# A change to a kernel

A Trainium2 kernel in raw Bass. Each change is traced through the code before it is run; then its result is given, and at the end why.

## The reference

~~~python
import jax
import jax.numpy as jnp
from jax import lax
import numpy as np
D_MODEL = 1024
BATCH = 1
SEQ = 1024
DEPTH = 1
HEAD_DIM = 64
N_HEADS = D_MODEL // HEAD_DIM
N_HEADS_SB = N_HEADS // 2
N_HEADS_DIL = N_HEADS - N_HEADS_SB
D_SB = N_HEADS_SB * HEAD_DIM
D_DIL = N_HEADS_DIL * HEAD_DIM
D_IN = 3 * D_SB + 3 * D_DIL
D_FF = 2816
DILATED_PATTERNS = ((128, 1), (512, 4), (2048, 16))
BLOCK = 128
ROPE_THETA = 10000.0
RMS_EPS = 1e-6
HALF_STEP = 0.5
kernel_name = 'hybrid_stickbreak_dilated_macaron'
def rmsnorm(x, gain):
    xf = x.astype(jnp.float32)
    y = xf * lax.rsqrt(jnp.mean(xf * xf, axis=-1, keepdims=True) + RMS_EPS)
    return (y * gain.astype(jnp.float32)).astype(x.dtype)
def swiglu(x, w_gate, w_up, w_down):
    return (jax.nn.silu(x @ w_gate) * (x @ w_up)) @ w_down
def rotary(t, positions):
    half = t.shape[-1] // 2
    inv_freq = ROPE_THETA ** (-jnp.arange(half, dtype=jnp.float32) / half)
    ang = positions.astype(jnp.float32)[:, None] * inv_freq[None, :]
    cos, sin = jnp.cos(ang), jnp.sin(ang)
    tf = t.astype(jnp.float32)
    t1, t2 = tf[..., :half], tf[..., half:]
    return jnp.concatenate([t1 * cos - t2 * sin, t2 * cos + t1 * sin], axis=-1).astype(t.dtype)
def split_heads(t, n_heads):
    b, s, _ = t.shape
    return t.reshape(b, s, n_heads, HEAD_DIM).transpose(0, 2, 1, 3)
def merge_heads(t):
    b, h, s, d = t.shape
    return t.transpose(0, 2, 1, 3).reshape(b, s, h * d)
def stick_breaking_attention(q, k, v):
    b, h, s, d = q.shape
    nb = s // BLOCK
    scale = d ** -0.5
    qb = q.reshape(b, h, nb, BLOCK, d).transpose(2, 0, 1, 3, 4)
    key_pos = jnp.arange(s)
    def one_block(args):
        q_blk, blk = args
        q_pos = blk * BLOCK + jnp.arange(BLOCK)
        z = jnp.einsum('bhqd,bhkd->bhqk', q_blk, k, preferred_element_type=jnp.float32) * scale
        mask = key_pos[None, :] < q_pos[:, None]
        log_beta = jax.nn.log_sigmoid(z)
        log_stay = jnp.where(mask, jax.nn.log_sigmoid(-z), 0.0)
        later = lax.cumsum(log_stay, axis=3, reverse=True) - log_stay
        weights = jnp.where(mask, jnp.exp(log_beta + later), 0.0)
        return jnp.einsum('bhqk,bhkd->bhqd', weights.astype(v.dtype), v)
    out = lax.map(one_block, (qb, jnp.arange(nb)))
    return out.transpose(1, 2, 0, 3, 4).reshape(b, h, s, d)
def _dilated_pattern(q, k, v, window, dilation):
    b, h, s, d = q.shape
    span = window // dilation
    n_comp = s // dilation
    nb = n_comp // BLOCK
    def to_blocks(t):
        t = t.reshape(b, h, n_comp, dilation, d).transpose(0, 1, 3, 2, 4)
        return t.reshape(b, h, dilation, nb, BLOCK, d)
    def with_previous(t):
        prev = jnp.pad(t, ((0, 0), (0, 0), (0, 0), (1, 0), (0, 0), (0, 0)))[:, :, :, :-1]
        return jnp.concatenate([prev, t], axis=4)
    qb = to_blocks(q)
    kb = with_previous(to_blocks(k))
    vb = with_previous(to_blocks(v))
    z = jnp.einsum('bhcnqd,bhcnkd->bhcnqk', qb, kb, preferred_element_type=jnp.float32) * (d ** -0.5)
    q_idx = jnp.arange(BLOCK)[:, None] + BLOCK
    k_idx = jnp.arange(2 * BLOCK)[None, :]
    dist = q_idx - k_idx
    band = (dist >= 0) & (dist <= span)
    has_prev = (jnp.arange(nb) > 0)[:, None, None] | (k_idx >= BLOCK)[None]
    valid = band[None] & has_prev
    z = jnp.where(valid, z, -jnp.inf)
    m = jnp.max(z, axis=-1, keepdims=True)
    p = jnp.exp(z - m)
    denom = jnp.sum(p, axis=-1, keepdims=True)
    o = jnp.einsum('bhcnqk,bhcnkd->bhcnqd', p, vb.astype(jnp.float32)) / denom
    lse = m + jnp.log(denom)
    def from_blocks(t):
        e = t.shape[-1]
        t = t.reshape(b, h, dilation, n_comp, e).transpose(0, 1, 3, 2, 4)
        return t.reshape(b, h, s, e)
    return from_blocks(o), from_blocks(lse)
def dilated_mixture_attention(q, k, v):
    s = q.shape[2]
    outs, lses = [], []
    for window, dilation in DILATED_PATTERNS:
        unit = BLOCK * dilation
        s_pad = -(-s // unit) * unit
        pad = ((0, 0), (0, 0), (0, s_pad - s), (0, 0))
        o, lse = _dilated_pattern(jnp.pad(q, pad), jnp.pad(k, pad), jnp.pad(v, pad), window, dilation)
        outs.append(o[:, :, :s])
        lses.append(lse[:, :, :s])
    alpha = jax.nn.softmax(jnp.stack(lses), axis=0)
    return jnp.sum(alpha * jnp.stack(outs), axis=0).astype(q.dtype)
def token_mixer(h, w_in, sb_out_norm, dil_out_norm, w_out):
    seq = h.shape[1]
    proj = h @ w_in
    cuts = [D_SB, 2 * D_SB, 3 * D_SB, 3 * D_SB + D_DIL, 3 * D_SB + 2 * D_DIL]
    q_sb, k_sb, v_sb, q_dl, k_dl, v_dl = jnp.split(proj, cuts, axis=-1)
    positions = jnp.arange(seq)
    o_sb = stick_breaking_attention(split_heads(q_sb, N_HEADS_SB), split_heads(k_sb, N_HEADS_SB),
                                    split_heads(v_sb, N_HEADS_SB))
    o_dl = dilated_mixture_attention(rotary(split_heads(q_dl, N_HEADS_DIL), positions),
                                     rotary(split_heads(k_dl, N_HEADS_DIL), positions),
                                     split_heads(v_dl, N_HEADS_DIL))
    merged = jnp.concatenate([rmsnorm(merge_heads(o_sb), sb_out_norm),
                              rmsnorm(merge_heads(o_dl), dil_out_norm)], axis=-1)
    return merged @ w_out
def setup_inputs(seed: int = 0) -> dict:
    key = jax.random.key(seed)
    ks = jax.random.split(key, 16)
    def normal(k, shape, scale):
        return jax.random.normal(k, shape, jnp.float32) * scale
    def gain(k, shape):
        return 1.0 + 0.02 * jax.random.normal(k, shape, jnp.float32)
    dm, df = D_MODEL ** -0.5, D_FF ** -0.5
    return {
        'x': normal(ks[0], (BATCH, SEQ, D_MODEL), 1.0),
        'ffn1_norm': gain(ks[1], (DEPTH, D_MODEL)),
        'ffn1_w_gate': normal(ks[2], (DEPTH, D_MODEL, D_FF), dm),
        'ffn1_w_up': normal(ks[3], (DEPTH, D_MODEL, D_FF), dm),
        'ffn1_w_down': normal(ks[4], (DEPTH, D_FF, D_MODEL), df),
        'mix_norm': gain(ks[5], (DEPTH, D_MODEL)),
        'w_in': normal(ks[6], (DEPTH, D_MODEL, D_IN), dm),
        'sb_out_norm': gain(ks[7], (DEPTH, D_SB)),
        'dil_out_norm': gain(ks[8], (DEPTH, D_DIL)),
        'w_out': normal(ks[9], (DEPTH, D_MODEL, D_MODEL), dm),
        'ffn2_norm': gain(ks[10], (DEPTH, D_MODEL)),
        'ffn2_w_gate': normal(ks[11], (DEPTH, D_MODEL, D_FF), dm),
        'ffn2_w_up': normal(ks[12], (DEPTH, D_MODEL, D_FF), dm),
        'ffn2_w_down': normal(ks[13], (DEPTH, D_FF, D_MODEL), df),
        'final_norm': gain(ks[14], (D_MODEL,)),
    }
def reference(x, ffn1_norm, ffn1_w_gate, ffn1_w_up, ffn1_w_down, mix_norm, w_in, sb_out_norm,
              dil_out_norm, w_out, ffn2_norm, ffn2_w_gate, ffn2_w_up, ffn2_w_down, final_norm):
    for layer in range(DEPTH):
        x = x + HALF_STEP * swiglu(rmsnorm(x, ffn1_norm[layer]), ffn1_w_gate[layer],
                                   ffn1_w_up[layer], ffn1_w_down[layer])
        x = x + token_mixer(rmsnorm(x, mix_norm[layer]), w_in[layer], sb_out_norm[layer],
                            dil_out_norm[layer], w_out[layer])
        x = x + HALF_STEP * swiglu(rmsnorm(x, ffn2_norm[layer]), ffn2_w_gate[layer],
                                   ffn2_w_up[layer], ffn2_w_down[layer])
    return rmsnorm(x, final_norm)
_drawn_inputs = setup_inputs
def setup_inputs(seed=0):
    import zlib
    import numpy as np
    out = dict(_drawn_inputs(seed))
    spreads = {}
    factors = {'ffn1_norm': 5.052,
     'sb_out_norm': 5.703,
     'dil_out_norm': 5.956,
     'ffn2_norm': 8.0,
     'final_norm': 2.873}
    for name, (base, spread) in spreads.items():
        noise = np.random.default_rng([zlib.crc32(name.encode()), seed]).standard_normal(out[name].shape)
        drawn = base * np.exp(spread * noise) if base else spread * noise
        out[name] = jnp.asarray(drawn.astype(out[name].dtype))
    for name, factor in factors.items():
        out[name] = (out[name] * factor).astype(out[name].dtype)
    return out
~~~

## The kernel

This version passes the check below. Parts that the changes do not touch are left out, as marked.

~~~python
from contextlib import ExitStack
import numpy as np
import concourse.bass as bass
from concourse import mybir
F32 = mybir.dt.float32
F32R = mybir.dt.float32r
ALU = mybir.AluOpType
ACT = mybir.ActivationFunctionType
P = 128
SEQ = 1024
D = 1024
DFF = 2816
HEAD = 64
HALF = 512
# ... lines 15 to 18 left out
PAIRS = 4
# ... lines 20 to 32 left out
def norm_scalar(act, s, b, x_loaded):
    for half in range(2):
# ... lines 35 to 43 left out
        act.activation(b.root[:, 4 * half:4 * half + 4], b.sumsq[:, 4 * half:4 * half + 4], ACT.Sqrt,
                       scale=1.0 / D, bias=b.eps[:, 0:1]).then_inc(s.root, 1)
# ... lines 46 to 49 left out
def norm_vector(dve, s, b):
    for half in range(2):
# ... lines 52 to 58 left out
        for j in range(KT):
            dve.wait_ge(s.hi, KT * half + j + 1)
            dve.scalar_tensor_tensor(out=b.xn_lo[:, j, half * HALF:(half + 1) * HALF], in0=b.ps[:, j, :],
                                     scalar=b.gain[:, j:j + 1],
                                     in1=b.xn_hi[:, j, half * HALF:(half + 1) * HALF].bitcast(F32),
                                     op0=ALU.mult, op1=ALU.subtract).then_inc(s.lo, 1)
def norm_tensor(pe, s, b):
    for half in range(2):
# ... lines 67 to 77 left out
def ffn_block(nc, b, sem, tag, w_gate, w_up, w_down, x_dram, x_loaded_from, x_store, final):
    with ExitStack() as ctx:
        def sb(name, shape, dt=F32):
            return ctx.enter_context(nc.sbuf_tensor(f"{tag}_{name}", shape, dt))
# ... lines 82 to 155 left out
        def _(act):
# ... lines 157 to 163 left out
            def split_down(c):
                act.wait_ge(y_ready, 16 * c + 1)
                act.wait_ge(down_loaded, 16 * (c + 1))
                for t in range(CH):
                    act.activation(down_hi[:, t, :], down_raw[:, t, :], ACT.Copy).then_inc(down_hi_done, 1)
            def chunk(c, k, first=False, last=False):
                if not first:
                    split_down(c - 1)
                for t in range(CH):
                    for half in range(2):
# ... lines 174 to 178 left out
                        act.activation(gate_act[half], b.ps[:, half, :], ACT.Silu).then_inc(silu_done, 1)
                        act.wait_ge(h_done, n + 1)
                        act.activation(h_hi[k][:, t, cols], h_full[half], ACT.Copy).then_inc(h_hi_done, 1)
# ... lines 182 to 204 left out
        def _(dve):
            def split_columns(c, t):
                dve.wait_ge(gate_hi_done, CH * c + t + 1)
                dve.tensor_tensor(gate_lo[t][:, :, :], gate_raw[:, :, t * P:(t + 1) * P],
                                  gate_hi[t][:, :, :].bitcast(F32), ALU.subtract).then_inc(gate_split, 1)
                dve.wait_ge(up_hi_done, CH * c + t + 1)
                dve.tensor_tensor(up_lo[t][:, :, :], up_raw[:, :, t * P:(t + 1) * P],
                                  up_hi[t][:, :, :].bitcast(F32), ALU.subtract).then_inc(up_split, 1)
            def split_down(c):
                for t in range(CH):
                    dve.wait_ge(down_hi_done, CH * c + t + 1)
                    dve.tensor_tensor(down_lo[:, t, :], down_raw[:, t, :], down_hi[:, t, :].bitcast(F32),
                                      ALU.subtract).then_inc(down_split, 1)
# ... lines 218 to 226 left out
            def chunk(c, k, first=False, last=False):
                if not first:
                    split_down(c - 1)
                for t in range(CH):
                    for half in range(2):
# ... lines 232 to 240 left out
                        dve.tensor_tensor(h_lo[k][:, t, cols], h_full[half], h_hi[k][:, t, cols].bitcast(F32),
                                          ALU.subtract).then_inc(h_split, 1)
# ... lines 243 to 268 left out
        def _(pe):
            def product(bank, hi, lo, half):
                cols = slice(half * HALF, (half + 1) * HALF)
                for k in range(KT):
                    pe.matmul(b.ps[:, bank, :], hi[:, k, :], b.xn_hi[:, k, cols], start=(k == 0), stop=False)
                    pe.matmul(b.ps[:, bank, :], hi[:, k, :], b.xn_lo[:, k, cols], start=False, stop=False)
                    last = pe.matmul(b.ps[:, bank, :], lo[:, k, :], b.xn_hi[:, k, cols], start=False,
# ... lines 276 to 288 left out
            def down_products(c, k):
                pe.wait_ge(h_split, 2 * CH * (c + 1))
                pe.wait_ge(down_split, CH * (c + 1))
                for t in range(TT):
                    for half in range(2):
                        g = 2 * t + half
                        pe.wait_ge(y_added, 16 * c + g + 1)
                        tok, cols = slice(t * P, (t + 1) * P), slice(half * HALF, (half + 1) * HALF)
                        for f in range(CH):
                            out = b.ps[:, BANK_Y + g % 4, :]
# ... lines 299 to 317 left out
            chunk(NCH - 1, (NCH - 1) % 2)
            down_products(NCH - 1, (NCH - 1) % 2)
STEPS = 8
# ... lines 321 to 337 stand in the diff
def mixer_norm_block(nc, b, sem):
    with ExitStack() as ctx:
        b.scaled = ctx.enter_context(nc.sbuf_tensor("mix_scaled", [P, 4, D], F32))
# ... lines 341 to 351 left out
def heads_block(nc, b, sem, w_in, ident, neg_mask, log_count, cos, sin, o_dram):
    with ExitStack() as ctx:
        def sb(name, shape, dt=F32):
            return ctx.enter_context(nc.sbuf_tensor(f"heads_{name}", shape, dt))
# ... lines 356 to 358 left out
        qk_hi = [[sb(f"{n}_hi{kind}", [P, SEQ], F32R) for n in "qk"] for kind in range(2)]
        qk_lo = [[sb(f"{n}_lo{kind}", [P, SEQ], F32R) for n in "qk"] for kind in range(2)]
        v_both = [sb(f"v_both{kind}", [P, TT, 2, P], F32R) for kind in range(2)]
        o_low = sb("o_low", [HEAD, QG])
        v_turned = sb("v_feature_major", [P, HALF])
# ... lines 364 to 370 left out
        rot_in, rot_swap, rot_out = sb("rot_in", [P, HALF]), sb("rot_swap", [P, HALF]), sb("rot_out", [P, HALF])
# ... lines 372 to 378 left out
        proj_ready, proj_free = sem("proj_ready"), sem("proj_free")
        sb_hi_done = sem("sb_qk_hi_done")
        rot_swapped, rot_cos, rot_sin, rot_sum = (sem(f"rot_{n}") for n in ("swapped", "cos", "sin", "sum"))
        rot_hi_done, rot_split = sem("rot_hi_done"), sem("rot_split")
# ... lines 383 to 387 left out
        turned, turn_hi_done, turn_split = sem("turned"), sem("turn_hi_done"), sem("turn_split")
# ... lines 389 to 391 left out
        BANK_PV, BANK_TURN, BANK_PROJ = 4, 5, 7
        z = [b.ps[:, 2 * a:2 * a + 2, :].rearrange("p a c -> p (a c)") for a in range(2)]
# ... lines 394 to 396 left out
        def run(it, kind):
            return 2 * it + kind
        @block.sync
        def _(sp):
            def load_weights(it, kind, piece):
                n = 3 * kind + piece
                slot = n % 2
                first = address(sp, (6 * it + n) * P)
                sp.wait_ge(w_split, 2 + 6 * it + n - 1)
                sp.dma_start(w_raw[slot][:, :, :], w_in[bass.ds(first, P), :].rearrange(
                    "p (k c) -> p k c", k=KT)).then_inc(w_loaded[slot], 16)
            def store_head(it, kind, head):
                rows = slice(head * HEAD, (head + 1) * HEAD)
                first = address(sp, kind * GROUP + it * P + head * HEAD)
                sp.wait_ge(o_copied, 1 + STEPS * run(it, kind) + 4 * head + 4)
                sp.dma_start(o_dram[bass.ds(first, HEAD), :], o_stage[rows, :]
                             ).then_inc(o_stored[head], 16)
            def one_run(it, kind, project=True, more=True):
# ... lines 415 to 435 stand in the diff
                one_run(it, SB_KIND)
                one_run(it, DIL_KIND)
            one_run(PAIRS - 1, SB_KIND, more=False)
            one_run(PAIRS - 1, DIL_KIND, project=False, more=False)
# ... lines 440 to 442 left out
        def _(pool):
            def products(it, s):
                for a in range(2):
                    nk = P * (2 * (s % 4) + a + 1)
                    beta = weight[s % 2][a][:, SEQ - nk:SEQ]
                    pool.wait_ge(products_ready, 2 * STEPS * it + 2 * s + a + 1)
                    pool.tensor_tensor(beta, beta, stay[s % 2][a][:, SEQ - nk + 1:SEQ + 1], ALU.mult
# ... lines 450 to 456 stand in the diff
                                   ALU.mult).then_inc(rot_cos, 1)
            def step(it, kind, s, project=True, last=False):
                it1, kind1 = pair_of(it, kind, 1)
                if s < STEPS - 1:
                    if kind == SB_KIND:
# ... lines 462 to 468 stand in the diff
                    step(it, kind, s, project, last)
            pool.wait_ge(tables_ready, 1)
            products(0, 0)
            with pool.Fori(0, PAIRS - 1) as it:
                one_run(it, SB_KIND)
                one_run(it, DIL_KIND)
            one_run(PAIRS - 1, SB_KIND)
            one_run(PAIRS - 1, DIL_KIND, project=False, last=True)
        @block.scalar
        def _(act):
            def split_weights(it, kind, piece):
# ... lines 480 to 487 stand in the diff
                nk = P * (2 * (s % 4) + a + 1)
                keys = slice(SEQ - nk, SEQ)
                act.wait_ge(z_ready, 1 + 2 * STEPS * run(it, SB_KIND) + 2 * s + a + 1)
                if not (isinstance(it, int) and it == 0 and s == 0):
                    act.wait_ge(turned, stage_free(it, SB_KIND, s))
# ... lines 493 to 495 left out
            def exponentials(it, s, a):
# ... lines 497 to 499 left out
                act.wait_ge(dil_negmax, 2 * STEPS * it + 2 * s + a + 1)
                act.activation(weight[s % 2][a][:, keys], weight[s % 2][a][:, keys], ACT.Exp, scale=SCALE,
                               bias=neg_max[:, c:c + 1], accum_out=row_sum[:, c:c + 1]).then_inc(dil_exp, 1)
            def elementwise(it, kind, s, a):
                if kind == SB_KIND:
                    gates(it, s, a)
# ... lines 506 to 512 stand in the diff
                act.wait_ge(turned, n + 1)
                for dst, cols in turn_parts(wt_hi, s, j):
                    last = act.activation(dst, b.ps[:, bank, cols], ACT.Copy)
                last.then_inc(turn_hi_done, 1)
            def v_hi_part(it, kind, half, n, bank):
                act.wait_ge(turned, n + 1)
                act.activation(v_both[kind][:, 4 * half:4 * half + 4, :, 0:HEAD],
                               b.ps[:, bank, :].rearrange("p (t h c) -> p t h c", h=2, c=HEAD), ACT.Copy
                               ).then_inc(turn_hi_done, 1)
            def projected(it, kind, j):
                piece, half = PRODUCTS[j]
                cols = slice(half * HALF, (half + 1) * HALF)
                act.wait_ge(proj_ready, 1 + HALVES * run(it, kind) + j + 1)
# ... lines 526 to 535 stand in the diff
                        for part in range(2):
                            src = head * HEAD + part * 32
                            dst = head * HEAD + (1 - part) * 32
                            act.dma_start(rot_swap[dst:dst + 32, :], rot_in[src:src + 32, :]
# ... lines 540 to 547 stand in the diff
                act.activation(o_low[:, :], b.ps[HEAD:P, BANK_PV, 0:QG], ACT.Copy).then_inc(o_low_done, 1)
            def step(it, kind, s, project=True, last=False):
                it1, kind1 = pair_of(it, kind, 1)
                it2, kind2 = pair_of(it, kind, 2)
                nit, nkind, ns = (it, kind, s + 1) if s < STEPS - 1 else (it1, kind1, 0)
                ahead = not (last and s == STEPS - 1)
                if ahead:
# ... lines 555 to 577 stand in the diff
                    values_low(it, kind, s)
# ... lines 579 to 594 stand in the diff
                one_run(it, SB_KIND)
                one_run(it, DIL_KIND)
            one_run(PAIRS - 1, SB_KIND)
            one_run(PAIRS - 1, DIL_KIND, project=False, last=True)
        @block.vector
        def _(dve):
            def split_weights(it, kind, piece):
                n = 3 * kind + piece
                slot = n % 2
                dve.wait_ge(w_hi_done, 6 * it + n + 1)
                dve.tensor_tensor(w_lo[slot][:, :, :], w_raw[slot][:, :, :], w_hi[slot][:, :, :].bitcast(F32),
                                  ALU.subtract).then_inc(w_split, 1)
            def scan(it, s, a):
                nk = P * (2 * (s % 4) + a + 1)
                dve.wait_ge(gates_ready, 2 * STEPS * it + 2 * s + a + 1)
                back = stay[s % 2][a][:, SEQ - nk:SEQ][:, ::-1]
                dve.tensor_tensor_scan(back, back, back, 1.0, ALU.mult, ALU.min).then_inc(products_ready, 1)
            def masked_max(it, s, a):
# ... lines 613 to 616 left out
                dve.wait_ge(z_ready, 1 + 2 * STEPS * run(it, DIL_KIND) + 2 * s + a + 1)
                dve.wait_ge(turned, stage_free(it, DIL_KIND, s))
# ... lines 619 to 622 left out
                dve.wait_ge(dil_max, 2 * STEPS * it + 2 * s + a + 1)
                dve.tensor_scalar(neg_max[:, c:c + 1], row_max[:, c:c + 1], -SCALE, None, ALU.mult
                                  ).then_inc(dil_negmax, 1)
            def normalize(it, s, a):
# ... lines 627 to 629 left out
                n = 2 * STEPS * it + 2 * s + a + 1
# ... lines 631 to 634 left out
                                  ALU.mult).then_inc(dil_weights, 1)
            def elementwise(it, kind, s, a):
                if kind == SB_KIND:
                    scan(it, s, a)
# ... lines 639 to 645 stand in the diff
                    last = dve.tensor_tensor(dst, b.ps[:, bank, cols], hi.bitcast(F32), ALU.subtract)
                last.then_inc(turn_split, 1)
            def v_lo_part(it, kind, half, n, bank):
                dve.wait_ge(turn_hi_done, n + 1)
                part = slice(4 * half, 4 * half + 4)
                dve.tensor_tensor(v_both[kind][:, part, :, HEAD:P],
                                  b.ps[:, bank, :].rearrange("p (t h c) -> p t h c", h=2, c=HEAD),
                                  v_both[kind][:, part, :, 0:HEAD].bitcast(F32), ALU.subtract
                                  ).then_inc(turn_split, 1)
            def values_out(it, kind, s):
                head, g = s // 4, s % 4
                rows = slice(head * HEAD, (head + 1) * HEAD)
                if g == 0:
                    dve.wait_ge(o_stored[head], 16 * (run(it, kind) + 1))
                dve.wait_ge(o_low_done, STEPS * run(it, kind) + s + 1)
                dve.tensor_tensor(o_stage[rows, g * QG:(g + 1) * QG], b.ps[0:HEAD, BANK_PV, 0:QG], o_low[:, :],
                                  ALU.add).then_inc(o_copied, 1)
# ... lines 663 to 676 stand in the diff
                dve.wait_ge(rot_cos, n + 1)
                dve.tensor_tensor(rot_out[:, :], rot_out[:, :], rot_swap[:, :], ALU.add).then_inc(rot_sum, 1)
# ... lines 679 to 687 stand in the diff
                it2, kind2 = pair_of(it, kind, 2)
# ... lines 689 to 713 stand in the diff
                    rotate(*rot)
                if ahead and nkind == DIL_KIND:
                    normalize(nit, ns, 1)
# ... lines 717 to 724 stand in the diff
            def one_run(it, kind, project=True, last=False):
                for s in range(STEPS):
                    step(it, kind, s, project, last)
            dve.wait_ge(tables_loaded, 16 * 4)
            dve.tensor_copy(neg_r[:, :], neg_f[:, :])
            dve.tensor_copy(ident_r[:, :], b.ident[:, :])
            for s in range(2):
# ... lines 732 to 748 stand in the diff
                one_run(it, SB_KIND)
                one_run(it, DIL_KIND)
            one_run(PAIRS - 1, SB_KIND)
            one_run(PAIRS - 1, DIL_KIND, project=False, last=True)
        @block.tensor
        def _(pe):
            def project(it, kind, u0, u1):
                for u in range(u0, u1):
                    j, k = u // KT, u % KT
                    piece, half = PRODUCTS[j]
                    n = 3 * kind + piece
                    hi, lo = w_hi[n % 2], w_lo[n % 2]
                    cols = slice(half * HALF, (half + 1) * HALF)
                    out = b.ps[:, BANK_PROJ, :]
                    if k == 0:
                        pe.wait_ge(w_split, 2 + 6 * it + n + 1)
                        pe.wait_ge(proj_free, 1 + HALVES * run(it, kind) + j)
# ... lines 766 to 770 left out
            def scores(it, kind, s):
                head, g = s // 4, s % 4
                rows = slice(head * HEAD, (head + 1) * HEAD)
# ... lines 774 to 782 stand in the diff
                    if s > 0 or kind == DIL_KIND:
                        before = (it, kind, s - 1) if s > 0 else (it, SB_KIND, STEPS - 1)
                        if before[1] == SB_KIND:
                            pe.wait_ge(gates_ready, 2 * STEPS * before[0] + 2 * before[2] + a + 1)
                        else:
                            pe.wait_ge(dil_max, 2 * STEPS * before[0] + 2 * before[2] + a + 1)
                    elif not (isinstance(it, int) and it == 0):
                        pe.wait_ge(dil_max, 2 * STEPS * it - 2 + a + 1)
                    qt = slice(i * P, (i + 1) * P)
                    for c0 in range(0, nk, HALF):
                        c1 = min(nk, c0 + HALF)
                        out = z[a][:, c0:c1]
                        pe.matmul(out, q_hi[rows, qt], k_hi[rows, c0:c1], start=True, stop=False)
                        if kind == SB_KIND and c1 == nk:
# ... lines 797 to 800 left out
            def turn_weights(it, kind, s, j, v_turn):
                g = s % 4
                n = turn_index(s, j, v_turn)
                if j == 0:
                    if kind == SB_KIND:
# ... lines 806 to 812 stand in the diff
                        if key > i:
                            continue
                        col = SEQ - P * (i + 1) + key * P
                        c = (2 * kk + a) * P
                        last = pe.transpose(b.ps[:, BANK_TURN + n % 2, c:c + P],
# ... lines 818 to 824 stand in the diff
                    last = pe.transpose(b.ps[:, bank, t * P:(t + 1) * P], v_turned[:, t * P:(t + 1) * P],
                                        b.ident[:, :])
# ... lines 827 to 833 stand in the diff
                    end = k == 2 * g + 1
                    cols = slice(P, QG) if end else slice(0, QG)
                    out, v = b.ps[:, BANK_PV, cols], v_both[kind][:, k, head, :]
                    pe.matmul(out, v, wt_hi[:, k, cols], start=(k == 0), stop=False)
# ... lines 838 to 840 left out
            def step(it, kind, s, proj=True, last=False):
                it1, kind1 = pair_of(it, kind, 1)
                nit, nkind, ns = (it, kind, s + 1) if s < STEPS - 1 else (it1, kind1, 0)
                if not (last and s == STEPS - 1):
# ... lines 845 to 853 stand in the diff
                    turn_weights(it, kind, s, j, proj)
                    if j > 0:
                        weighted_values(it, kind, s, j - 1, proj)
                if proj:
                    project(it1, kind1, *units_between(s, s % 4 + 1))
                if s == STEPS - 1:
                    weighted_values(it, kind, s, s % 4, proj)
            def one_run(it, kind, proj=True, last=False):
                for s in range(STEPS):
                    step(it, kind, s, proj, last)
            pe.sem_inc(proj_free, 1)
            pe.sem_inc(proj_ready, 1)
            pe.sem_inc(pv_ready, 1)
            pe.sem_inc(o_copied, 1)
            pe.sem_inc(rot_split, 1)
            pe.sem_inc(z_ready, 1)
# ... lines 870 to 877 stand in the diff
                one_run(it, DIL_KIND)
            one_run(PAIRS - 1, SB_KIND)
            one_run(PAIRS - 1, DIL_KIND, proj=False, last=True)
def stage_free(it, kind, s):
    v_turn = not (isinstance(it, int) and it == PAIRS - 1 and kind == DIL_KIND)
    if s < 2:
# ... lines 884 to 890 stand in the diff
    if j < s % 4:
        return [(dst[:, 2 * j:2 * j + 2, :], slice(0, 2 * QG))]
    return [(dst[:, 2 * j, :], slice(0, QG)), (dst[:, 2 * j + 1, P:QG], slice(QG + P, 2 * QG))]
def output_block(nc, b, sem, o_dram, x_dram, w_out, group_gain):
    with ExitStack() as ctx:
        def sb(name, shape, dt=F32):
            return ctx.enter_context(nc.sbuf_tensor(f"out_{name}", shape, dt))
        o_raw = [sb(f"o_raw{i}", [P, SEQ]) for i in range(3)]
        o_sq = [sb(f"o_sq{i}", [P, SEQ]) for i in range(2)]
        w_raw = [sb(f"w_raw{i}", [P, D]) for i in range(3)]
        w_hi, w_lo = sb("w_hi", [P, KT, D], F32R), sb("w_lo", [P, KT, D], F32R)
# ... lines 902 to 925 left out
        def _(act):
            for f in range(KT):
                act.wait_ge(o_loaded[f % 3], 16 * (f // 3 + 1))
                act.activation(b.xn_hi[:, f, :], o_raw[f % 3][:, :], ACT.Copy, scale=group_gain[:, f:f + 1]
# ... lines 930 to 934 left out
                act.activation(w_hi[:, f, :], w_raw[f % 3][:, :], ACT.Copy).then_inc(w_hi_done, 1)
            act.wait_ge(sums_ready, KT)
            act.activation(root[:, :], b.ps[:, BANK_SUM, 0:2 * TT], ACT.Sqrt, scale=1.0 / GROUP,
                           bias=b.eps[:, 0:1]).then_inc(root_done, 1)
        @block.vector
        def _(dve):
            dve.memset(ones[:, :], 1.0).then_inc(ones_set, 1)
            for f in range(KT):
                dve.wait_ge(o_hi_done, f + 1)
                dve.scalar_tensor_tensor(out=b.xn_lo[:, f, :], in0=o_raw[f % 3][:, :],
                                         scalar=group_gain[:, f:f + 1], in1=b.xn_hi[:, f, :].bitcast(F32),
                                         op0=ALU.mult, op1=ALU.subtract).then_inc(o_split, 1)
                dve.wait_ge(w_hi_done, f + 1)
                dve.tensor_tensor(w_lo[:, f, :], w_raw[f % 3][:, :], w_hi[:, f, :].bitcast(F32), ALU.subtract
# ... lines 949 to 952 left out
            for t in range(TT):
                dve.wait_ge(x_loaded[t], 16)
                for half in range(2):
                    g = 2 * t + half
                    cols = slice(half * HALF, (half + 1) * HALF)
# ... lines 958 to 998 left out
    half = HEAD // 2
# ... lines 1000 to 1012 left out
def build(nc, a, out):
    x_dram = nc.dram_tensor("x_between", [SEQ, D], F32, kind="Internal").ap()
    o_dram = nc.dram_tensor("o_between", [D, SEQ], F32, kind="Internal").ap()
    with ExitStack() as ctx:
        def sem(name):
            return ctx.enter_context(nc.semaphore(name))
        def sb(name, shape, dt=F32):
            return ctx.enter_context(nc.sbuf_tensor(name, shape, dt))
        b = Buffers()
        b.ps = ctx.enter_context(nc.psum_tensor("banks", [P, 8, HALF], F32))
# ... lines 1023 to 1037 left out
        with nc.sbuf_tensor("x_first", [P, TT, D], F32) as x_first:
# ... lines 1039 to 1044 left out
        heads_block(nc, b, sem, a["w_in"], None, a["neg_c"], a["log_count_c"], a["cos_c"], a["sin_c"], o_dram)
        with (nc.sbuf_tensor("x_second", [P, TT, D], F32) as x_second,
              nc.sbuf_tensor("final_gain_sb", [P, D], F32) as final_gain):
# ... lines 1048 to 1051 left out
            with nc.Block() as block:
                @block.sync
                def _(sp):
                    sp.dma_start(b.final_gain[:, :], a["final_norm"].to_broadcast([P, D])).then_inc(loaded, 16)
                    sp.wait_ge(loaded, 16 * 6)
            ffn_block(nc, b, sem, "ffn2", a["ffn2_w_gate"], a["ffn2_w_up"], a["ffn2_w_down"], None, None, out, True)
def kernel(**inputs):
    import concourse.bacc as bacc
    from concourse.bass_utils import run_bass_kernel_spmd as run
    nc = bacc.Bacc("TRN2", target_bir_lowering=False, num_devices=1, dynamic_dma_scratch_size=1024)
    def feature_tiles(v):
        return np.ascontiguousarray(v.reshape(-1, P).T)
    def column_blocks(w, width):
        return w.reshape(KT, P, -1, width).transpose(2, 1, 0, 3).reshape(-1, KT * width)
    i = {k: np.asarray(v) for k, v in inputs.items()}
    arrays = {
        "x": i["x"].reshape(SEQ, D),
# ... lines 1069 to 1072 left out
        "final_norm": i["final_norm"].reshape(1, D),
        **constants(),
    }
    for name in ("ffn1_w_down", "w_out", "ffn2_w_down"):
        arrays[name] = i[name][0]
# ... lines 1078 to 1084 stand in the diff
    build(nc, a, out)
    r = run(nc, [arrays], core_ids=[0])
    return r.results[0]["out_dram"].reshape(1, SEQ, D)
~~~

## The check

Each version is built for the chip and then run in the instruction-level simulator with its race detector on. The run must end, and the outputs must be finite and agree with the reference within bounds. A version can fail by a data race, a semaphore race, a deadlock, NaN or inf, wrong values, a read of memory that it has not written, or a refusal by the build. The simulator fills memory that was never written with NaN and refuses most reads of bytes that still belong to an earlier tile. The race detector takes semaphore waits and drains, with what follows from them, as order. Queue order serves between TensorE's matmuls and transposes, except in the row-tile case below; on another engine it does not order a compute instruction's write after an earlier compute instruction's read, whatever the distance. It also counts as data races, when nothing orders them, two engines on one PSUM bank and 32-partition quadrant, reads included; two matmuls from different row tiles of one tiling mode into one bank and quadrant; and two Pool instructions in which different Q7 cores both read or both write the same 16 partitions, the cores being counted from each operand's start partition. A wait on an engine's compute instruction covers its earlier compute instructions. Most reads of SBUF or PSUM bytes last written under another tensor's name are refused, padding included.

## Change 1, to the kernel above

~~~diff
--- before.py
+++ after.py
@@ -321,17 +321,20 @@
 QG = 256
 SB_KIND, DIL_KIND = 0, 1
 HALVES = 6
-V, Q, K = 0, 1, 2
-PRODUCTS = ((V, 0), (V, 1), (Q, 0), (K, 0), (Q, 1), (K, 1))
+Q, K, V = 0, 1, 2
+PRODUCTS = ((Q, 0), (K, 0), (Q, 1), (K, 1), (V, 0), (V, 1))
+ROTATED = 4
 UNITS = ((2, 2), (1, 2, 1), (2, 2, 2, 2), (1, 2, 2, 2, 1), (4, 4), (1, 2, 1), (1, 1, 1, 1), (1, 1, 1, 2, 3))
 ENDS = {1: 0, 2: 1, 3: 2, 4: 3, 6: 4, 7: 5}
-V_TURN = {2: 0, 3: 1}
 TURNS = 22
 def turn_index(s, j, v_turn):
-    n = sum(u % 4 + 1 for u in range(s)) + j
-    if v_turn:
-        n += sum(1 for u in V_TURN if u < s) + (s in V_TURN)
-    return n
+    return 1 + sum(u % 4 + 1 for u in range(s)) + j + (v_turn and s == STEPS - 1)
+def v_turned_in(it, kind, s, project):
+    if s == 0:
+        return it, kind, 1
+    if s == STEPS - 1 and project:
+        return it + (kind + 1) // 2, (kind + 1) % 2, 0
+    return None
 def units_between(s, j):
     start = sum(map(sum, UNITS[:s])) + sum(UNITS[s][:j])
     return start, start + UNITS[s][j]
@@ -415,21 +418,21 @@
                 it1, kind1 = pair_of(it, kind, 1)
                 it2, kind2 = pair_of(it, kind, 2)
                 if project:
-                    load_weights(it1, kind1, K)
+                    load_weights(it1, kind1, V)
                 if more:
-                    load_weights(it2, kind2, V)
+                    load_weights(it2, kind2, Q)
                 store_head(it, kind, 0)
                 if more:
-                    load_weights(it2, kind2, Q)
+                    load_weights(it2, kind2, K)
                 store_head(it, kind, 1)
             sp.sem_inc(w_split, 2)
             for dst, src in ((neg_f, neg_mask), (log_count_sb, log_count), (cos_sb, cos), (sin_sb, sin)):
                 sp.dma_start(dst[:, :], src[:, :]).then_inc(tables_loaded, 16)
-            load_weights(0, 0, V)
             load_weights(0, 0, Q)
             load_weights(0, 0, K)
-            load_weights(0, 1, V)
+            load_weights(0, 0, V)
             load_weights(0, 1, Q)
+            load_weights(0, 1, K)
             sp.sem_inc(o_stored[0], 16)
             sp.sem_inc(o_stored[1], 16)
             with sp.Fori(0, PAIRS - 1) as it:
@@ -450,7 +453,7 @@
                                        ).then_inc(sb_weights, 1)
             def rotate_cos(it, j):
                 half = PRODUCTS[j][1]
-                n = 4 * it + j - 2
+                n = ROTATED * it + j
                 pool.wait_ge(proj_free, 1 + HALVES * run(it, DIL_KIND) + j + 1)
                 pool.wait_ge(rot_split, 1 + n)
                 pool.tensor_tensor(rot_out[:, :], rot_in[:, :], cos_sb[:, half * HALF:(half + 1) * HALF],
@@ -462,7 +465,7 @@
                         products(it, s + 1)
                 elif not last and kind1 == SB_KIND:
                     products(it1, 0)
-                if project and kind1 == DIL_KIND and ENDS.get(s, 0) >= 2:
+                if project and kind1 == DIL_KIND and ENDS.get(s, HALVES) < ROTATED:
                     rotate_cos(it1, ENDS[s])
             def one_run(it, kind, project=True, last=False):
                 for s in range(STEPS):
@@ -480,8 +483,8 @@
                 n = 3 * kind + piece
                 slot = n % 2
                 act.wait_ge(w_loaded[slot], 16 * (3 * it + n // 2 + 1))
-                done = {Q: 0, K: 2, V: -1}[piece]
-                if not (piece == V and isinstance(it, int) and run(it, kind) == 0):
+                done = {Q: -2, K: 0, V: 3}[piece]
+                if not (piece != V and isinstance(it, int) and run(it, kind) == 0):
                     act.wait_ge(proj_ready, 1 + HALVES * run(it, kind) + done)
                 act.activation(w_hi[slot][:, :, :], w_raw[slot][:, :, :], ACT.Copy).then_inc(w_hi_done, 1)
             def gates(it, s, a):
@@ -506,7 +509,7 @@
                 else:
                     exponentials(it, s, a)
             def weights_hi(it, kind, s, j, v_turn):
-                n = 2 + TURNS * run(it, kind) + turn_index(s, j, v_turn)
+                n = 1 + TURNS * run(it, kind) + turn_index(s, j, v_turn)
                 bank = BANK_TURN + turn_index(s, j, v_turn) % 2
                 if j == 0:
                     act.wait_ge(pv_ready, 1 + STEPS * run(it, kind) + s)
@@ -526,10 +529,10 @@
                 if piece == V:
                     act.activation(v_turned[:, :], b.ps[:, BANK_PROJ, :], ACT.Copy).then_inc(proj_free, 1)
                 elif kind == SB_KIND:
-                    act.activation(qk_hi[kind][piece - 1][:, cols], b.ps[:, BANK_PROJ, :], ACT.Copy
+                    act.activation(qk_hi[kind][piece][:, cols], b.ps[:, BANK_PROJ, :], ACT.Copy
                                    ).then_inc(sb_hi_done, 1)
                 else:
-                    act.wait_ge(rot_split, 1 + 4 * it + j - 2)
+                    act.wait_ge(rot_split, 1 + ROTATED * it + j)
                     act.activation(rot_in[:, :], b.ps[:, BANK_PROJ, :], ACT.Copy).then_inc(proj_free, 1)
                     act.wait_ge(proj_free, 1 + HALVES * run(it, kind) + j + 1)
                     for head in range(2):
@@ -540,8 +543,8 @@
                                           ).then_inc(rot_swapped, 16)
             def rotated_hi(it, j):
                 piece, half = PRODUCTS[j]
-                act.wait_ge(rot_sum, 4 * it + j - 2 + 1)
-                act.activation(qk_hi[DIL_KIND][piece - 1][:, half * HALF:(half + 1) * HALF], rot_out[:, :],
+                act.wait_ge(rot_sum, ROTATED * it + j + 1)
+                act.activation(qk_hi[DIL_KIND][piece][:, half * HALF:(half + 1) * HALF], rot_out[:, :],
                                ACT.Copy).then_inc(rot_hi_done, 1)
             def values_low(it, kind, s):
                 act.wait_ge(pv_ready, 1 + STEPS * run(it, kind) + s + 1)
@@ -555,23 +558,21 @@
                     elementwise(nit, nkind, ns, 0)
                 if s > 0:
                     values_low(it, kind, s - 1)
-                if project and s == 3:
-                    split_weights(it1, kind1, K)
-                if project and s in V_TURN:
+                if project and s == 4:
+                    split_weights(it1, kind1, V)
+                if v_turned_in(it, kind, s, project):
                     i = turn_index(s, -1, True)
-                    v_hi_part(it1, kind1, V_TURN[s], 2 + TURNS * run(it, kind) + i, BANK_TURN + i % 2)
+                    v_hi_part(*v_turned_in(it, kind, s, project), 1 + TURNS * run(it, kind) + i, BANK_TURN + i % 2)
                 for j in range(s % 4 + 1):
                     weights_hi(it, kind, s, j, project)
                     if j == 0 and ahead:
                         elementwise(nit, nkind, ns, 1)
                     if j == 1 and s == 7 and more_after(it, project):
-                        split_weights(it2, kind2, V)
-                if s == 0 and kind == DIL_KIND:
-                    rotated_hi(it, 5)
-                if project and kind1 == DIL_KIND and s > 0 and ENDS.get(s - 1, 0) >= 2:
+                        split_weights(it2, kind2, Q)
+                if project and kind1 == DIL_KIND and ENDS.get(s - 1, HALVES) < ROTATED:
                     rotated_hi(it1, ENDS[s - 1])
                 if project and s == 0:
-                    split_weights(it1, kind1, Q)
+                    split_weights(it1, kind1, K)
                 if project and s in ENDS:
                     projected(it1, kind1, ENDS[s])
                 if s == STEPS - 1:
@@ -579,16 +580,16 @@
             def one_run(it, kind, project=True, last=False):
                 for s in range(STEPS):
                     step(it, kind, s, project, last)
-            split_weights(0, 0, V)
             split_weights(0, 0, Q)
+            split_weights(0, 0, K)
             for j in range(HALVES):
                 projected(0, 0, j)
-                if j < 2:
-                    v_hi_part(0, 0, j, j, BANK_TURN + j)
-                if j == 1:
-                    split_weights(0, 0, K)
+                if j == 2:
+                    split_weights(0, 0, V)
+                if j == 3:
+                    split_weights(0, 1, Q)
                 if j == 4:
-                    split_weights(0, 1, V)
+                    v_hi_part(0, 0, 0, 0, BANK_TURN + 1)
             elementwise(0, SB_KIND, 0, 0)
             elementwise(0, SB_KIND, 0, 1)
             with act.Fori(0, PAIRS - 1) as it:
@@ -639,7 +640,7 @@
                 else:
                     masked_max(it, s, a)
             def weights_lo(it, kind, s, j, v_turn):
-                n = 2 + TURNS * run(it, kind) + turn_index(s, j, v_turn)
+                n = 1 + TURNS * run(it, kind) + turn_index(s, j, v_turn)
                 bank = BANK_TURN + turn_index(s, j, v_turn) % 2
                 dve.wait_ge(turn_hi_done, n + 1)
                 for (dst, cols), (hi, _) in zip(turn_parts(wt_lo, s, j), turn_parts(wt_hi, s, j)):
@@ -663,14 +664,14 @@
             def projected_lo(it, j):
                 piece, half = PRODUCTS[j]
                 cols = slice(half * HALF, (half + 1) * HALF)
-                dve.wait_ge(sb_hi_done, 4 * it + j - 2 + 1)
-                dve.tensor_tensor(qk_lo[SB_KIND][piece - 1][:, cols], b.ps[:, BANK_PROJ, :],
-                                  qk_hi[SB_KIND][piece - 1][:, cols].bitcast(F32), ALU.subtract
+                dve.wait_ge(sb_hi_done, ROTATED * it + j + 1)
+                dve.tensor_tensor(qk_lo[SB_KIND][piece][:, cols], b.ps[:, BANK_PROJ, :],
+                                  qk_hi[SB_KIND][piece][:, cols].bitcast(F32), ALU.subtract
                                   ).then_inc(proj_free, 1)
             def rotate(it, j):
                 half = PRODUCTS[j][1]
                 cols = slice(half * HALF, (half + 1) * HALF)
-                n = 4 * it + j - 2
+                n = ROTATED * it + j
                 dve.wait_ge(rot_swapped, 64 * (n + 1))
                 dve.tensor_tensor(rot_swap[:, :], rot_swap[:, :], sin_sb[:, cols], ALU.mult).then_inc(rot_sin, 1)
                 dve.wait_ge(rot_sin, n + 1)
@@ -679,9 +680,9 @@
             def rotated_lo(it, j):
                 piece, half = PRODUCTS[j]
                 cols = slice(half * HALF, (half + 1) * HALF)
-                dve.wait_ge(rot_hi_done, 4 * it + j - 2 + 1)
-                dve.tensor_tensor(qk_lo[DIL_KIND][piece - 1][:, cols], rot_out[:, :],
-                                  qk_hi[DIL_KIND][piece - 1][:, cols].bitcast(F32), ALU.subtract
+                dve.wait_ge(rot_hi_done, ROTATED * it + j + 1)
+                dve.tensor_tensor(qk_lo[DIL_KIND][piece][:, cols], rot_out[:, :],
+                                  qk_hi[DIL_KIND][piece][:, cols].bitcast(F32), ALU.subtract
                                   ).then_inc(rot_split, 1)
             def step(it, kind, s, project=True, last=False):
                 it1, kind1 = pair_of(it, kind, 1)
@@ -689,25 +690,23 @@
                 nit, nkind, ns = (it, kind, s + 1) if s < STEPS - 1 else (it1, kind1, 0)
                 ahead = not (last and s == STEPS - 1)
                 rot = None
-                if s == 0 and kind == DIL_KIND:
-                    rot = (it, 5)
-                if project and kind1 == DIL_KIND and s > 0 and ENDS.get(s - 1, 0) >= 2:
+                if project and kind1 == DIL_KIND and ENDS.get(s - 1, HALVES) < ROTATED:
                     rot = (it1, ENDS[s - 1])
                 if ahead:
                     elementwise(nit, nkind, ns, 0)
                 if s > 0:
                     values_out(it, kind, s - 1)
-                if project and s == 3:
-                    split_weights(it1, kind1, K)
-                if project and s in V_TURN:
+                if project and s == 4:
+                    split_weights(it1, kind1, V)
+                if v_turned_in(it, kind, s, project):
                     i = turn_index(s, -1, True)
-                    v_lo_part(it1, kind1, V_TURN[s], 2 + TURNS * run(it, kind) + i, BANK_TURN + i % 2)
+                    v_lo_part(*v_turned_in(it, kind, s, project), 1 + TURNS * run(it, kind) + i, BANK_TURN + i % 2)
                 for j in range(s % 4 + 1):
                     weights_lo(it, kind, s, j, project)
                     if j == 0 and ahead:
                         elementwise(nit, nkind, ns, 1)
                     if j == 1 and s == 7 and more_after(it, project):
-                        split_weights(it2, kind2, V)
+                        split_weights(it2, kind2, Q)
                 if ahead and nkind == DIL_KIND:
                     normalize(nit, ns, 0)
                 if rot:
@@ -717,8 +716,8 @@
                 if rot:
                     rotated_lo(*rot)
                 if project and s == 0:
-                    split_weights(it1, kind1, Q)
-                if project and kind1 == SB_KIND and ENDS.get(s, 0) >= 2:
+                    split_weights(it1, kind1, K)
+                if project and kind1 == SB_KIND and ENDS.get(s, HALVES) < ROTATED:
                     projected_lo(it1, ENDS[s])
                 if s == STEPS - 1:
                     values_out(it, kind, s)
@@ -732,17 +731,17 @@
                 for a in range(2):
                     ones = dve.memset(stay[s][a][:, SEQ:SEQ + 1], 1.0)
             ones.then_inc(tables_ready, 1)
-            split_weights(0, 0, V)
             split_weights(0, 0, Q)
+            split_weights(0, 0, K)
             for j in range(HALVES):
-                if j < 2:
-                    v_lo_part(0, 0, j, j, BANK_TURN + j)
-                else:
+                if j < ROTATED:
                     projected_lo(0, j)
-                if j == 1:
-                    split_weights(0, 0, K)
+                if j == 2:
+                    split_weights(0, 0, V)
+                if j == 3:
+                    split_weights(0, 1, Q)
                 if j == 4:
-                    split_weights(0, 1, V)
+                    v_lo_part(0, 0, 0, 0, BANK_TURN + 1)
             elementwise(0, SB_KIND, 0, 0)
             elementwise(0, SB_KIND, 0, 1)
             with dve.Fori(0, PAIRS - 1) as it:
@@ -774,9 +773,9 @@
                 (q_hi, k_hi), (q_lo, k_lo) = qk_hi[kind], qk_lo[kind]
                 if s in (0, 2):
                     if kind == SB_KIND:
-                        pe.wait_ge(proj_free, 1 + HALVES * run(it, kind) + (4 if s == 0 else 6))
+                        pe.wait_ge(proj_free, 1 + HALVES * run(it, kind) + (2 if s == 0 else 4))
                     else:
-                        pe.wait_ge(rot_split, 1 + 4 * it + (2 if s == 0 else 4))
+                        pe.wait_ge(rot_split, 1 + ROTATED * it + (2 if s == 0 else 4))
                 for a in range(2):
                     i = 2 * g + a
                     nk = P * (i + 1)
@@ -806,7 +805,7 @@
                         pe.wait_ge(sb_weights, 2 * STEPS * it + 2 * s + 2)
                     else:
                         pe.wait_ge(dil_weights, 2 * STEPS * it + 2 * s + 2)
-                pe.wait_ge(turn_split, 2 + TURNS * run(it, kind) + n - 1)
+                pe.wait_ge(turn_split, 1 + TURNS * run(it, kind) + n - 1)
                 for kk in range(2):
                     for a in range(2):
                         key, i = 2 * j + kk, 2 * g + a
@@ -818,7 +817,7 @@
                                             weight[s % 2][a][:, col:col + P], b.ident[:, :])
                 last.then_inc(turned, 1)
             def turn_v(it, kind, half, bank, before):
-                pe.wait_ge(proj_free, 1 + HALVES * run(it, kind) + half + 1)
+                pe.wait_ge(proj_free, 1 + HALVES * run(it, kind) + ROTATED + half + 1)
                 if before is not None:
                     pe.wait_ge(turn_split, before)
                 for t in range(4):
@@ -827,7 +826,7 @@
                 last.then_inc(turned, 1)
             def weighted_values(it, kind, s, j, v_turn):
                 head, g = s // 4, s % 4
-                pe.wait_ge(turn_split, 2 + TURNS * run(it, kind) + turn_index(s, j, v_turn) + 1)
+                pe.wait_ge(turn_split, 1 + TURNS * run(it, kind) + turn_index(s, j, v_turn) + 1)
                 if j == 0:
                     pe.wait_ge(o_copied, 1 + STEPS * run(it, kind) + s)
                 for k in (2 * j, 2 * j + 1):
@@ -845,9 +844,9 @@
                     scores(nit, nkind, ns)
                 if s > 0:
                     weighted_values(it, kind, s - 1, (s - 1) % 4, proj)
-                if proj and s in V_TURN:
+                if v_turned_in(it, kind, s, proj):
                     i = turn_index(s, -1, True)
-                    turn_v(it1, kind1, V_TURN[s], BANK_TURN + i % 2, 2 + TURNS * run(it, kind) + i - 1)
+                    turn_v(*v_turned_in(it, kind, s, proj), BANK_TURN + i % 2, 1 + TURNS * run(it, kind) + i - 1)
                 for j in range(s % 4 + 1):
                     if proj:
                         project(it1, kind1, *units_between(s, j))
@@ -870,8 +869,8 @@
             pe.wait_ge(tables_ready, 1)
             for j in range(HALVES):
                 project(0, 0, KT * j, KT * (j + 1))
-                if j < 2:
-                    turn_v(0, 0, j, BANK_TURN + j, None)
+                if j == ROTATED:
+                    turn_v(0, 0, 0, BANK_TURN + 1, None)
             scores(0, SB_KIND, 0)
             with pe.Fori(0, PAIRS - 1) as it:
                 one_run(it, SB_KIND)
@@ -884,7 +883,7 @@
         n = turn_index(s + STEPS - 2, (s - 2) % 4, True) + 1 - TURNS
     else:
         n = turn_index(s - 2, (s - 2) % 4, v_turn) + 1
-    return 2 + TURNS * (2 * it + kind) + n
+    return 1 + TURNS * (2 * it + kind) + n
 def more_after(it, project):
     return project and not (isinstance(it, int) and it == PAIRS - 1)
 def turn_parts(dst, s, j):
@@ -1078,7 +1077,7 @@
     for name in ("ffn1_w_gate", "ffn1_w_up", "ffn2_w_gate", "ffn2_w_up"):
         arrays[name] = column_blocks(i[name][0], CH * P)
     blocks = column_blocks(i["w_in"][0], P).reshape(2, 3, PAIRS, P, D)
-    arrays["w_in"] = blocks[:, [2, 0, 1]].transpose(2, 0, 1, 3, 4).reshape(-1, D)
+    arrays["w_in"] = blocks.transpose(2, 0, 1, 3, 4).reshape(-1, D)
     arrays = {f"in_{k}": np.ascontiguousarray(v) for k, v in arrays.items()}
     a = {k[3:]: nc.dram_tensor(k, v.shape, F32, kind="ExternalInput").ap() for k, v in arrays.items()}
     out = nc.dram_tensor("out_dram", [SEQ, D], F32, kind="ExternalOutput").ap()
~~~

### Trace

1. The hunks, in order.
- Constants: pieces become Q, K, V = 0, 1, 2. `PRODUCTS` puts V last. `ROTATED = 4` is new. `turn_index` starts at 1 and adds one more in step 7. `v_turned_in` is new.
- Sync: weight load order; buffers `w_raw`, semaphore `w_split`.
- Pool: index and step condition of `rotate_cos`.
- Scalar: `done` table, `qk_hi` index, turn base 2 to 1, split and V places, prologue.
- Vector: the same for `qk_lo`, `rotate`, the splits, `v_lo_part`, prologue.
- Tensor: wait values in `scores`, `turn_v`, `turn_weights`, `weighted_values`; prologue turns one V half in bank `BANK_TURN + 1`.
- `stage_free` base 2 to 1; the host's `w_in` permutation goes.

2. Host layout. `column_blocks` gives 24 blocks in the order q, k, v of each kind, reshaped `(2, 3, PAIRS, P, D)`. `transpose(2, 0, 1, 3, 4)` gives block 6·it + 3·kind + piece, and `address(sp, (6 * it + n) * P)` reads exactly that. The new numbering matches.

3. Weight slots. With n counted globally, n and n−2 share a slot. Is the old operand still in use when a split overwrites it?
- Q of run r replaces K of run r−1, last read by product 3 there. The wait is 1+6r−2 = 1+6(r−1)+4, met when that product is done.
- K replaces V of run r−1, last read by product 5. The wait is 1+6r.
- V replaces Q of its own run, last read by product 2. The wait is 1+6r+3.

All three are exact. The wait is skipped only for Q and K of run 0, the first users of their slots. `w_lo` is covered because the vector engine waits for `w_hi_done`, which follows the scalar engine's wait.

4. Split and load order. Prologue splits are Q0, K0, V0, Q1. Run r then splits K(r+1) in step 0, V(r+1) in step 4 and Q(r+2) in step 7. Scalar and vector agree. Loads are Q0 K0 V0 Q1 K1, then V(r+1), Q(r+2), K(r+2) per run: the same sequence. Load n waits `w_split` ≥ 2+n−1, so split n−2 is done. K(r+2) stands behind `store_head(…, 0)`, which needs step 3's value copy, made in step 4; K(r+2) is first split in step 0 of run r+1. No circle. The last pair: (2, DIL) loads Q and K of (3, DIL), (3, SB) loads V, and `more_after` stops the step 7 split.

5. Product timing. `UNITS` sums to 4, 4, 8, 8, 8, 4, 4, 8, so products end in steps 1, 2, 3, 4, 6, 7, as `ENDS` states. K starts in step 2, after its split in step 0. V starts in step 5, after its split in step 4, and that split waits for product 2, ended in step 3. Q of the next run starts in the next step 0, after its split in step 7.

6. Apart from the tensor engine's initial `pe.sem_inc(proj_free, 1)`, `proj_free` has increments from two engines: vector for SB products 0 to 3, scalar for V and for every DIL product. Can two be open at once? `pe.wait_ge(proj_free, 1 + HALVES * run(it, kind) + j)` precedes each product, and the evacuation waits on that product's `proj_ready`. The increments form a chain.

7. Turn counts. Run-local indices: step 0 has V at 0 and weights at 1; steps 1 to 6 reach 16; step 7 has V at 17 and weights at 18 to 21. The total is 22 = `TURNS`. One prologue turn makes the base 1. The prologue uses bank 6, index 0 bank 5, index 21 bank 6, and the next index 0 bank 5: they alternate. Turn 1+22r+n waits `turn_split` ≥ 1+22r+n−1, which is the turn two earlier completed. In run 0 the V turn waits for 0, correct for a bank no turn has used. In the last run step 7 has no V turn, and its weights take 17 to 20 consistently.

8. `stage_free`. For s=0, `turn_index(6, 2, True)` = 16 gives 1+22r−5, the completed last turn of the previous run's step 6. For s=1 it is 21+1−22 = 0, giving 1+22r. At it=0, s=1 that is 1, met by the prologue's turn; the staging buffer is at its first use there. For s≥2 the flag does not matter, since s−2 ≤ 5.

9. `v_turned` is one buffer for two halves. Half 0 is written in step 6 and turned in step 7. The scalar engine's `v_hi_part` of step 7 waits `turned` before its `projected` of product 5 overwrites the buffer. Half 1 is turned in step 0 of the next run, and the next write comes in step 6. The prologue follows the same order at j=4 and j=5. `turn_v` waits 1+6·run+4+half+1, the count after the matching copy. In run 0's step 0 that is 7, reached by prologue product 5.

10. `v_both[kind]`. Does any product read half 1 before it is written? Step 0's `weighted_values` waits for index 1's split, after index 0 in the vector engine's order, so both halves are in place. The previous reader is run r−2, and `turned` from a later transpose covers those matmuls. `v_turned_in` returns half 1 also where `project` is false, so the last DIL run gets it.

11. Rotation. Products 0 to 3 end in steps 1 to 4, rotated in steps 2 to 5. The default `HALVES` keeps steps 0 and 5 from being taken as product 0. At ACT step s: `rotated_hi(j−1)`, then `projected(j)`, which waits `rot_split` ≥ 1+4it+j. Vector step s finishes `rotated_lo(j−1)` without needing `projected(j)`. Pool step s issues `products` first, then `rotate_cos(j)`, which waits for both. A cycle through Pool? `rotate` of j comes in vector step s+1 and waits for Pool's step s, whose `products` need only scans of vector step s. The chain runs forward. `rot_in`, `rot_swap` and `rot_out` are reused only after `rot_split`.

12. `scores`. Steps 0 and 1 touch keys and queries below 512, so products 0 and 1: waits 2. Step 2 first goes past 512: waits 4. The last DIL rotation is in SB step 5, before scores of DIL step 0 are issued in step 7. `qk_hi` and `qk_lo` are indexed by piece 0 or 1 only, V taking its own branch. Old readers of a kind's buffers precede the next projection on the tensor queue, and `proj_ready` covers them.

13. Step 0 on the tensor queue: next scores, then `turn_v` half 1, which needs ACT's step 7 `projected`. That stands before the final `values_low`, and product 5 was issued before the final weighted values. It progresses. Tuple truth and `it + 0` raise no register comparison.

14. No fault was found. The riskiest access is the single `v_turned` rewritten by product 5; `act.wait_ge(turned, n + 1)` in step 7's `v_hi_part` closes it. The left-out lines of `project` are assumed only to wait and increment as their counters imply. The forecast is a pass.

Verdict before the run: it passes the check (chance of passing: 88 in 100).

### Result

The version passed the check.

## Why change 1 passed

A near version gave wrong values:

~~~text
output 0 (1, 1024, 1024): relative error 9.393e-01 (under 2e-2 is asked for); farthest at (0, 498, 65): 6.0822834968566895 for -8.024349212646484
~~~

From that version to this one:

~~~diff
--- before.py
+++ after.py
@@ -1078,5 +1078,5 @@
         arrays[name] = column_blocks(i[name][0], CH * P)
     blocks = column_blocks(i["w_in"][0], P).reshape(2, 3, PAIRS, P, D)
-    arrays["w_in"] = blocks[:, [2, 0, 1]].transpose(2, 0, 1, 3, 4).reshape(-1, D)
+    arrays["w_in"] = blocks.transpose(2, 0, 1, 3, 4).reshape(-1, D)
     arrays = {f"in_{k}": np.ascontiguousarray(v) for k, v in arrays.items()}
     a = {k[3:]: nc.dram_tensor(k, v.shape, F32, kind="ExternalInput").ap() for k, v in arrays.items()}
~~~

The change renumbers the pieces from V, Q, K = 0, 1, 2 to `Q, K, V = 0, 1, 2`, and the device picks a weight block purely by number: `address(sp, (6 * it + n) * P)` with `n = 3 * kind + piece`. The host must therefore store each pair's blocks in that order. `proj` is cut into q, k, v for each kind, so `blocks` has axes kind, piece, pair, row and column with the pieces already in q, k, v order. `blocks.transpose(2, 0, 1, 3, 4).reshape(-1, D)` then puts piece p at block 6·it + 3·kind + p, which is what the load reads.

The near version kept `blocks[:, [2, 0, 1]]`. There number 0 held V's weights, 1 held Q's and 2 held K's, so the kernel used V's projection as queries, Q's as keys and K's as values. Shapes, waits and buffers were the same, so no race, hang or refusal could show it. The run ended with finite values and a relative error of 9.393e-01 against the 2e-2 asked for. The two versions differ only in that line. The rule comes from the code: the host's block order must equal the device's piece numbers.

On a chip. No chip run of this version is shown, and a pass in the simulator leaves that open.

The trace in hindsight. The forecast was right. Step 2 decided it: it checked the host's order against `(6 * it + n) * P`, the one line that separates the passing version from the near one. The recount agrees on the `done` waits (products 3, 5 and 2), the `UNITS` sums, the 22 turns with their banks, the `stage_free` values and the 7 in `turn_v`. Step 14 named the reuse of `v_turned` as the riskiest access. That access is closed as described, but the near run failed at the host layout. Step 14 also rested on the left-out lines of `project`, and step 13 took the register arithmetic in `v_turned_in` as legal for the builder; the pass settles both for the checker.

To carry over. When a change renumbers the pieces that index a packed weight array, recompute from the host's reshape and transpose which block each new number reads, because a stale permutation leaves shapes and waits intact and gives only wrong values.
